# A change to a kernel

A Trainium2 kernel in Tile. Each change is traced through the code before it is run; then its result is given, and at the end why.

## The inputs

From the reference program:

~~~python
D_MODEL = 1024
BATCH = 1
SEQ = 512
DEPTH = 1
N_META = 16
SSM_WIDTH = 1024
SSM_GROUP = 16
SSM_GROUPS = SSM_WIDTH // SSM_GROUP
SSM_STATE = 64
DT_MIN = 1e-3
DT_MAX = 1e-1
HGRN_WIDTH = 1024
HGRN_HEAD_DIM = 128
HGRN_HEADS = HGRN_WIDTH // HGRN_HEAD_DIM
HGRN_CHUNK = 16
D_FF = 2816
CONV_WIDTH = 3
EPS = 1e-6
IN_COLS = SSM_WIDTH + 4 * HGRN_WIDTH + 2 * D_MODEL
GRID_W = 64
N_MEM = 256
HEAD_DIM = 64
NA_HEADS = 6
NA_WIDTH = NA_HEADS * HEAD_DIM
NA_WIN_ROWS = 8
NA_WIN_COLS = 16
RW_HEADS = 6
RW_WIDTH = RW_HEADS * HEAD_DIM
DECAY_LORA = 64
AAA_LORA = 64
GATE_LORA = 128
MEM_HEADS = 4
MEM_WIDTH = MEM_HEADS * HEAD_DIM
N_BRANCH = 3
N_EXPERTS = 16
EC_CAPACITY = 2
EXPERT_FF = 2 * D_MODEL
RMS_EPS = 1e-6
GN_EPS = 64e-5
IN_WIDTHS = (NA_WIDTH, NA_WIDTH, NA_WIDTH, RW_WIDTH, RW_WIDTH, RW_WIDTH, DECAY_LORA, AAA_LORA, GATE_LORA, MEM_WIDTH, D_MODEL, D_MODEL, D_MODEL)
D_IN = sum(IN_WIDTHS)
_drawn_inputs = setup_inputs
def setup_inputs(seed=0):
    out = dict(first_inputs(seed))
    for name, value in second_inputs(seed + 1).items():
        if name != "x":
            out[name + "_2"] = value
    return out
def setup_inputs(seed=0):
    import zlib
    import numpy as np
    out = dict(_drawn_inputs(seed))
    spreads = {}
    factors = {'ssm_lambda_re': 64.0,
     'ssm_b_re': 3.042,
     'ssm_b_im': 3.367,
     'ssm_c_re': 3.165,
     'ssm_c_im': 3.294,
     'hgrn_norm_g': 4.797,
     'ffn_norm_g': 2.764,
     'conv_b': 4.631,
     'norm_mix_g_2': 3.333,
     'norm_mem_g_2': 8.0,
     'na_rpb_2': 32.689,
     'rw_mu_w_2': 25.702,
     'rw_w2_2': 2.913,
     'rw_a0_2': 3.421,
     'rw_k_k_2': 55.52,
     'rw_k_a_2': 5.349,
     'rw_ln_g_2': 44.136,
     'rw_ln_b_2': 58.128,
     'norm_ffn_g_2': 11.905,
     'norm_final_g_2': 7.766}
    for name, (base, spread) in spreads.items():
        noise = np.random.default_rng([zlib.crc32(name.encode()), seed]).standard_normal(out[name].shape)
        drawn = base * np.exp(spread * noise) if base else spread * noise
        out[name] = jnp.asarray(drawn.astype(out[name].dtype))
    for name, factor in factors.items():
        out[name] = (out[name] * factor).astype(out[name].dtype)
    return out
~~~

## The kernel

This version passes the check below. Parts that the changes do not touch are left out, as marked.

~~~python
import math
from contextlib import ExitStack
import numpy as np
import concourse.bass as bass
import concourse.tile as tile
from concourse import mybir
F32 = mybir.dt.float32
F32R = mybir.dt.float32r
BF16 = mybir.dt.bfloat16
I32 = mybir.dt.int32
AF = mybir.ActivationFunctionType
ALU = mybir.AluOpType
AX = mybir.AxisListType
PSUM = bass.MemoryType.PSUM
DRAM = bass.MemoryType.DRAM
D = 1024
L1 = 528
LT = 516
# ... lines 19 to 25 stand in the diff
    def __enter__(self):
        k, tc = self.k, self.k.tc
        self.g = ExitStack()
        k.tp = self.g.enter_context(tc.tile_pool(name="t" + self.name, bufs=1))
        k.acc = self.g.enter_context(tc.tile_pool(name="a" + self.name, bufs=self.na, space=PSUM))
# ... lines 31 to 33 left out
class Kern:
    def __init__(self, tc, ap, ctx):
# ... lines 36 to 42 left out
        self.dr = ctx.enter_context(tc.tile_pool(name="dr", bufs=1, space=DRAM))
    def phase(self, name, acc=2, ps=4):
# ... lines 45 to 47 left out
    def nm(self, s):
        self.n += 1
        return f"{s}_{self.n}"
    def B(self, shape, tag, dt=F32):
        return self.big.tile(shape, dt, tag=tag, name=self.nm(tag))
    def T(self, shape, tag, dt=F32, bufs=1):
        return self.tp.tile(shape, dt, tag=tag, name=self.nm(tag), bufs=max(bufs, TWO.get(tag, 1)))
    def PS(self, shape, tag="ps"):
        return self.ps.tile(shape, F32, tag=tag, name=self.nm(tag))
    def ACC(self):
        return self.acc.tile([128, 2, 512], F32, tag="acc", name=self.nm("acc"))
    def ACC1(self):
        return self.acc.tile([128, 512], F32, tag="acc1", name=self.nm("acc1"))
    def consts(self):
        nc = self.nc
        self.ident = self.B([128, 128], "ident")
# ... lines 64 to 66 left out
        self.pv = self.B([128, PV_W], "pv")
# ... lines 68 to 71 left out
    def split(self, hi, lo, src, eng=None):
# ... lines 73 to 100 left out
    def dense(self, src, z, off=0, width=264):
        w = self.load_w(src, 8)
        acc = self.ACC()
# ... lines 104 to 106 left out
    def sumsq(self, srcs, n, w):
        nc = self.nc
        acc = self.ACC() if n == 2 else self.ACC1().unsqueeze(1)
        nk = len(srcs)
        for k, s in enumerate(srcs):
            sq = self.T([128, self.nw], self.nt[k % 2])
# ... lines 113 to 121 left out
        nc.scalar.activation(out, out, AF.Exp, scale=-0.5)
# ... lines 123 to 126 left out
    def rsqrt_small(self, out, x, t):
        v = self.nc.vector
        ti = t.bitcast(I32)
        oi = out.bitcast(I32)
        v.tensor_scalar(ti, x.bitcast(I32), 1, None, ALU.logical_shift_right)
        v.tensor_scalar(oi, ti, -1, 0x5F3759DF, ALU.mult, ALU.add)
        for _ in range(3):
            v.tensor_tensor(t, out, out, ALU.mult)
            v.scalar_tensor_tensor(t, t, -0.5, x, ALU.mult, ALU.mult)
            v.scalar_tensor_tensor(out, t, 1.5, out, ALU.add, ALU.mult)
    def rstd(self, srcs, n, w):
        ms = self.sumsq(srcs, n, w)
        r = self.T([128, n, w], self.nt[4])
        tmp = self.T([128, n, w], self.nt[5])
# ... lines 141 to 179 left out
        dt, mag, th, kk, r = t(), t(), t(), t(), t()
# ... lines 181 to 196 left out
        nc.scalar.activation(sh, r, AF.Sin, scale=0.5)
# ... lines 198 to 259 left out
        ps_ = slice(8 * qt, 8 * qt + 8)
# ... lines 261 to 272 left out
        for pr in range(8):
# ... lines 274 to 332 left out
        ps_ = slice(8 * qt, 8 * qt + 8)
# ... lines 334 to 427 left out
    def hgrn_head(self, h, z, yb, alt=None):
        nc = self.nc
        v = nc.vector
        W = self.ap["w_in"]
        def T(tag, shape=(128, 17, 32), dt=F32, bufs=1):
            if alt is not None and tag in alt:
                n = 1
                for d in shape[1:]:
                    n *= d
                x = alt[tag][0:shape[0], 0:n]
                if len(shape) == 3:
                    x = x.rearrange("p (a b) -> p a b", a=shape[1])
                return x
            return self.T(list(shape), tag, dt, bufs)
# ... lines 442 to 448 left out
        nc.scalar.activation(fb, accf, AF.Tanh, scale=0.5)
# ... lines 450 to 457 left out
        nc.scalar.activation(sg, accg, AF.Tanh, scale=0.5)
# ... lines 459 to 464 left out
        cum = T("hcum")
        v.tensor_tensor_scan(flat(cum), flat(self.reset), flat(lf), 0.0, ALU.mult, ALU.add)
        v.tensor_tensor(lf, cum, bc(cum[:, :, 15:16], [128, 17, 32]), ALU.subtract)
        A = T("hA")
        nc.scalar.activation(flat(A), flat(lf), AF.Exp)
        Bm = T("hB")
        nc.scalar.activation(flat(Bm), flat(lf), AF.Exp, scale=-1.0)
# ... lines 472 to 480 left out
        ko = T("hlf")
# ... lines 482 to 488 left out
        PT = self.PT[h % 2]
# ... lines 490 to 492 left out
        pt = self.PS([128, 4, 128])
# ... lines 494 to 496 left out
        pt = self.PS([128, 4, 128])
# ... lines 498 to 526 left out
        ss = T("hss", (128, 5))
# ... lines 528 to 533 left out
        rs = T("hrs", (128, 5))
# ... lines 535 to 541 left out
        pt = self.PS([128, 4, 128])
# ... lines 543 to 554 left out
        A = self.ap
# ... lines 556 to 668 left out
    def dense2(self, srcs, z, evac, nk=8):
        for i, src in enumerate(srcs):
            w = self.load_w(src, nk)
            acc = self.ACC1()
            self.mm3(acc, w, z, nk, slice(0, 512))
            evac(i, acc)
# ... lines 675 to 677 left out
        nc.vector.tensor_reduce(m, s, AX.X, ALU.max, negate=True)
        for i in range(n):
            nc.scalar.activation(s[:, i], s[:, i], AF.Exp, bias=m[:, i:i + 1], accum_out=ssum[:, i:i + 1])
    def attn_tail(self, s, n, vt, out):
        nc = self.nc
        pt = self.PS([128, n, 2, 128])
# ... lines 684 to 686 left out
        P = self.T([128, n, 2, 128], "attP", bufs=2)
# ... lines 688 to 691 left out
    def na(self, z, yh, yl):
        nc = self.nc
        v = nc.vector
        W = self.ap["w_in_2"]
        mask = self.T([128, 4, 32], "namask")
# ... lines 697 to 699 left out
        for pr in range(3):
            t = {}
            def ev(i, acc):
                x = self.T([128, 512], ("naq", "nak", "nav")[i])
                t[i] = x
                xv = x.rearrange("p (w r) -> p w r", r=8)
                av = acc.rearrange("p (r w) -> p w r", r=8)
                if i == 0:
                    nc.scalar.activation(xv, av[:, ::-1, ::-1], AF.Copy, scale=0.125)
                else:
                    nc.scalar.copy(xv, av)
# ... lines 711 to 722 left out
            for hh in range(2):
                h = 2 * pr + hh
                p0 = 64 * hh
                bt = self.T([128, 8, 48], "nabt", bufs=2)
                src = self.ap["rpb"][h]
# ... lines 728 to 753 left out
            pv = p.rearrange("p b (w r) -> p (b w) r", r=8)[:, ::-1, ::-1]
# ... lines 755 to 758 left out
    def mem_kv(self):
# ... lines 760 to 768 left out
        W = self.ap["w_mem_kv_2"]
        acc = self.ACC1().rearrange("p (j t) -> p j t", j=2)
# ... lines 771 to 774 left out
        acc = self.ACC1().rearrange("p (j t) -> p j t", j=2)
# ... lines 776 to 786 left out
    def mem_attn(self, z, yh, yl):
        nc = self.nc
        v = nc.vector
        qs = []
        def ev(i, acc):
            x = self.T([128, 512], ("naq", "nak")[i])
            nc.scalar.activation(x, acc, AF.Copy, scale=0.125)
            qs.append(x)
        self.dense2([self.ap["w_in_2"][:, 2560 + 128 * i:2688 + 128 * i] for i in range(2)], z, ev)
        for pr in range(2):
# ... lines 797 to 819 left out
            for b in range(4):
                nc.tensor.transpose(p[:, b], ot[:, b].rearrange("p h d -> p (h d)"), self.ident)
            self.split(yh[:, pr], yl[:, pr], p.rearrange("p b t -> p (b t)"))
    def rw_setup(self, z):
        nc = self.nc
        v = nc.vector
        W = self.ap["w_in_2"]
        prm = self.T([128, 8, 6], "rwprm")
        nc.sync.dma_start(prm, self.ap["rwprm"])
        self.prm = prm
        self.om = self.T([128, 3, 6], "rwom")
        v.tensor_scalar(self.om, prm[:, 0:3], -1.0, 1.0, ALU.mult, ALU.add)
        self.wa0 = self.T([128, 2, 6], "rwwa0")
        v.tensor_scalar(self.wa0, prm[:, 3:5], 0.5, None, ALU.mult)
        self.oka = self.T([128, 6], "rwoka")
        v.tensor_scalar(self.oka, prm[:, 6], -1.0, 1.0, ALU.mult, ALU.add)
        mul = self.T([128, 4], "rwmul")
        nc.sync.dma_start(mul[:, 0:2], self.ap["rwmul"])
        v.tensor_scalar(mul[:, 2:4], mul[:, 0:2], -1.0, 1.0, ALU.mult, ALU.add)
# ... lines 839 to 1101 stand in the diff
        y = self.yacc.rearrange("p a h v -> p (a h) v")
        g2 = self.T([128, 384], "rwwa2")
        nc.sync.dma_start(g2, self.ap["rwg2"])
        sg = self.T([128, 512], "x3")
        def ev(i, acc):
            nc.scalar.activation(sg, acc, AF.Tanh, scale=0.5)
            v.tensor_scalar(sg, sg, 0.5, 0.5, ALU.mult, ALU.add)
        self.dense2([self.ap["w_in_2"][:, 2432:2560]], z, ev)
        mn = self.T([128, 24], "rwmn")
# ... lines 1111 to 1117 stand in the diff
        nc.scalar.activation(sq, y, AF.Square)
        v.tensor_reduce(vr, sq, AX.X, ALU.add)
        v.tensor_scalar(vr, vr, 1.0 / 64, 64e-5, ALU.mult, ALU.add)
        self.rsqrt_small(rs, vr, t)
        v.tensor_tensor(y, y, bc(rs.unsqueeze(2), [128, 24, 64]), ALU.mult)
        for pr in range(3):
            p = self.PS([128, 4, 128])
            for a in range(4):
                nc.tensor.transpose(p[:, a], self.yacc[:, a, 2 * pr:2 * pr + 2].rearrange("p h v -> p (h v)"), self.ident)
            pg = self.PS([128, 512])
            nc.tensor.matmul(pg, g2[:, 128 * pr:128 * pr + 128], sg, start=True, stop=True)
            o = self.T([128, 512], ("x0", "x2")[pr % 2])
            v.tensor_scalar(o, p.rearrange("p a t -> p (a t)"), self.pvc("rw_ln_g", pr), self.pvc("rw_ln_b", pr), ALU.mult, ALU.add)
            v.tensor_tensor(o, o, self.bonus[:, pr], ALU.add)
            v.tensor_tensor(o, o, pg, ALU.mult)
            self.split(yh[:, pr], yl[:, pr], o)
    def merge_units(self, z, gate, wname, y, nk, tags, first):
        A = self.ap
        v = self.nc.vector
        def unit(j):
            c = slice(128 * j, 128 * j + 128)
            t = self.T([128, 512], tags[j % 2])
            def ev1(i, acc):
                self.nc.scalar.activation(t, acc, AF.Tanh, scale=0.5)
            def ev2(i, acc):
                v.scalar_tensor_tensor(t, t, 1.0, acc, ALU.add, ALU.mult)
                m = self.merged[:, j]
                if first:
                    self.nc.scalar.copy(m, t)
                else:
                    v.tensor_tensor(m, m, t, ALU.add)
            self.dense2([A["w_in_2"][:, gate + 128 * j:gate + 128 * j + 128]], z, ev1)
            self.dense2([A[wname][:, c]], y, ev2, nk)
        return [lambda j=j: unit(j) for j in range(8)]
    def second(self, x):
        nc = self.nc
        mid = ExitStack()
        mp = mid.enter_context(self.tc.tile_pool(name="mid", bufs=1))
        self.nw = 512
        xd = self.dr.tile([1024, 512], F32, name="xd")
        zh = self.B([128, 8, 512], "Z1", F32R)
        zl = self.B([128, 8, 512], "A1", F32R)
# ... lines 1160 to 1166 stand in the diff
            nc.sync.dma_start(xd.rearrange("(k p) t -> p k t", p=128), x)
            self.norm_split(x, "mix_g2", 0, 1, 512, zh, zl)
            self.mem_kv()
            self.na(z, yh, yl)
            self.mem_attn(z, mem_h, mem_l)
        with self.phase("2b", 2, 6):
            self.merged = self.B([128, 8, 512], "Z2")
            fill = self.merge_units(z, 2816, "w_branch_na_2", (yh, yl), 3, ("g0", "g0"), True)
            fill += self.merge_units(z, 4864, "w_branch_mem_2", (mem_h, mem_l), 2, ("g0", "g0"), False)
            def filler(n):
                for _ in range(n):
                    if fill:
# ... lines 1179 to 1190 stand in the diff
            self.rw_out(z, rh, rl)
            for u in self.merge_units(z, 3840, "w_branch_rw_2", (rh, rl), 3, ("g0", "g0"), False):
# ... lines 1193 to 1195 left out
    def tok_rstd(self, x, rs):
        nc = self.nc
        ss = self.T([128, 4], "mss")
        t = self.T([128, 4], "mst")
        for b in range(4):
            j = self.T([128, D], "mjunk")
            nc.scalar.activation(j, x[:, b], AF.Square, accum_out=ss[:, b:b + 1])
        nc.vector.tensor_scalar(ss, ss, 1.0 / D, EPS, ALU.mult, ALU.add)
        self.rsqrt_small(rs, ss, t)
    def moe(self, xd):
        nc = self.nc
        v = nc.vector
        A = self.ap
        with self.phase("2c", 2, 6):
# ... lines 1210 to 1223 left out
            x2 = self.B([128, 4, D], "A1")
            lg = self.PS([16, 512])
            def ev(j, acc):
                xj = self.T([128, 512], "mact", bufs=2)
                v.scalar_tensor_tensor(xj, acc, 0.5, xr[j], ALU.mult, ALU.add)
                pt = self.PS([128, 4, 128])
                for b in range(4):
                    nc.tensor.transpose(pt[:, b], xj[:, 128 * b:128 * b + 128], self.ident)
                nc.scalar.copy(x2[:, :, 128 * j:128 * j + 128], pt)
                nc.tensor.matmul(lg, wr[:, j], xj, start=(j == 0), stop=(j == 7))
# ... lines 1234 to 1239 left out
            rs = self.T([128, 4], "mrs")
# ... lines 1241 to 1264 left out
            ps_ = self.PS([128, 4, 16])
# ... lines 1266 to 1333 left out
        v.tensor_scalar(gt, a, t, 0.0, ALU.is_gt, ALU.add, accum_out=ng)
# ... lines 1335 to 1344 left out
    def experts(self, xe, tv, slot, x2, cst):
        nc = self.nc
        v = nc.vector
        A = self.ap
# ... lines 1349 to 1358 left out
        for e in range(16):
            es = slice(64 * e, 64 * e + 64)
            pb = self.PS([128, 512])
# ... lines 1362 to 1364 left out
            py = self.ACC1()
            for f in range(2):
# ... lines 1367 to 1381 left out
                pt = self.PS([128, 4, 128])
# ... lines 1383 to 1404 left out
PV_W = 0
# ... lines 1406 to 1416 left out
def layout(I):
    I = {k: np.asarray(v) for k, v in I.items()}
# ... lines 1419 to 1421 left out
    pv = np.zeros((128, PV_W), f)
# ... lines 1423 to 1444 left out
    ld = np.repeat(I["ssm_log_dt"][0].reshape(32, 2).T[:, None], 64, 1).reshape(128, 32)
# ... lines 1446 to 1456 left out
    for hh in range(16):
        sd[16 + hh, :, hh] = d[:, hh]
    o["sdd"] = sd.reshape(32, 1024)
    for n in ("w_in", "ssm_w_glu", "w_ssm_proj", "w_hgrn_proj", "w_out", "w_up", "w_down"):
        o[n] = np.ascontiguousarray(I[n][0])
    for n in ("w_in", "w_mem_kv", "w_branch_na", "w_branch_rw", "w_branch_mem", "w_out"):
        o[n + "_2"] = np.ascontiguousarray(I[n + "_2"][0])
# ... lines 1464 to 1466 left out
    mu = I["rw_mu_rkv_2"][0]
    one = lambda n: I["rw_" + n + "_2"][0]
    o["rwprm"] = np.ascontiguousarray(np.stack(
        [dk(mu[:, i]) for i in range(3)] + [dk(one("w0")), dk(one("a0")), dk(one("k_k")), dk(one("k_a")), dk(one("r_k").reshape(384))], 1))
    o["rwmul"] = np.ascontiguousarray(np.concatenate([one("mu_w"), one("mu_a")], 1).T)
    o["rwwa2"] = np.ascontiguousarray(np.concatenate([one("w2").transpose(1, 0, 2), one("a2").transpose(1, 0, 2)], 0))
    o["rwg2"] = np.ascontiguousarray(one("g2"))
    i64 = np.arange(64)
# ... lines 1475 to 1493 stand in the diff
    o["rpb"] = np.ascontiguousarray(np.stack([rp[:, :, i:i + 48] for i in range(16)], 1))
    w = np.arange(64)
    cs = np.clip(w - 8, 0, 48)
    mk = np.zeros((4, 16, 8, 32), f)
    for b in range(4):
        col = 63 - (16 * b + np.arange(16))
        key = (32, 24, 8, 0)[b] + np.arange(32)
        ok = (key[None, :] >= cs[col][:, None]) & (key[None, :] < cs[col][:, None] + 16)
        mk[b] = np.where(ok, 0.0, -1e30)[:, None]
    o["namask"] = np.ascontiguousarray(mk.reshape(4, 128, 32).transpose(1, 0, 2))
    s = np.arange(32)
    o["cmask"] = np.tile((s[:, None] <= s[None, :]).astype(np.int32), (4, 1))
    o["w_router_2"] = np.ascontiguousarray(I["w_router_2"][0])
    o["ffn_g2"] = np.ascontiguousarray(I["norm_ffn_g_2"].reshape(1, 1024))
    o["final_g2"] = np.ascontiguousarray(I["norm_final_g_2"].reshape(1, 1024))
    for n in ("gate", "up", "down"):
# ... lines 1510 to 1528 left out
~~~

## The check

Each version is built for the chip and then run in the instruction-level simulator with its race detector on. The run must end, and the outputs must be finite and agree with the reference within bounds. A version can fail by a data race, a semaphore race, a deadlock, NaN or inf, wrong values, a read of memory that it has not written, or a refusal by the build. The simulator fills memory that was never written with NaN and refuses most reads of bytes that still belong to an earlier tile. Tile gives a tile its slot at its first write; tiles of one tag take their slots in the order in which the code first writes them, while other ready work may be reordered; a deadlock over slots is found when the kernel is built.

## Change 1, to the kernel above

~~~diff
--- before.py
+++ after.py
@@ -19,7 +19,7 @@
 EPS = 1e-6
 def bc(ap, shape):
     return ap.to_broadcast(shape)
-TWO = {"rwr": 2, "rwk": 2}
+TWO = {}
 class _Phase:
     def __init__(self, k, name, acc, ps):
         self.k, self.name, self.na, self.np = k, name, acc, ps
@@ -839,263 +839,263 @@
         wa2 = self.T([128, 2, 384], "rwwa2")
         nc.sync.dma_start(wa2, self.ap["rwwa2"])
         self.wa2 = wa2
-        self.rwm = self.T([128, 5, 64], "rwmask")
+        self.rwm = self.T([128, 4, 64], "rwmask")
         nc.sync.dma_start(self.rwm, self.ap["rwmask"])
-        self.fold = self.T([128, 64], "rwfold")
-        nc.sync.dma_start(self.fold, self.ap["fold"])
         self.bd = self.T([128, 128], "rwbd")
         nc.sync.dma_start(self.bd, self.ap["bd64"])
-        self.sel = self.T([128, 2, 4], "rwsel")
-        nc.sync.dma_start(self.sel, self.ap["rwsel"])
         self.rwreset = self.T([128, 8, 64], "rwreset", BF16)
         nc.gpsimd.memset(self.rwreset, 1.0)
-        nc.gpsimd.memset(self.rwreset[0:64, :, 0:1], 0.0)
-        nc.gpsimd.memset(self.rwreset[64:128, :, 63:64], 0.0)
+        nc.gpsimd.memset(self.rwreset[:, :, 0:1], 0.0)
         sl = self.B([128, 4096], "A5")
         self.lm = [sl[:, 0:512], sl[:, 512:1024]]
         self.yacc = sl[:, 1024:2560].rearrange("p (a h v) -> p a h v", a=4, h=6)
         self.bonus = sl[:, 2560:4096].rearrange("p (a t) -> p a t", a=3)
-        lat = self.T([128, 512], "x0")
-        self.dense2([W[:, 2304:2432]], z, lambda i, acc: nc.scalar.copy(lat, acc))
+        lat = [self.T([128, 512], "x0", bufs=2), self.T([128, 512], "x0", bufs=2)]
+        def ev(i, acc):
+            nc.scalar.copy(lat[0], acc)
+            nc.scalar.copy(lat[1], acc[:, ::-1])
+        self.dense2([W[:, 2304:2432]], z, ev)
         for d in range(2):
             o = self.lm[d]
-            v.tensor_scalar(o, lat, mul[:, 2 + d:3 + d], None, ALU.mult)
-            dst, src = (slice(1, 512), slice(0, 511)) if d == 0 else (slice(0, 511), slice(1, 512))
-            v.scalar_tensor_tensor(o[:, dst], lat[:, src], mul[:, d:d + 1], o[:, dst], ALU.mult, ALU.add)
+            v.tensor_scalar(o, lat[d], mul[:, 2 + d:3 + d], None, ALU.mult)
+            v.scalar_tensor_tensor(o[:, 1:], lat[d][:, :-1], mul[:, d:d + 1], o[:, 1:], ALU.mult, ALU.add)
             nc.scalar.activation(o[0:64], o[0:64], AF.Tanh)
         t = self.B([128, 4096], "A2")
-        self.rwA = t[:, 0:2048].rearrange("p (h c t) -> p h c t", h=2, c=8)
-        self.rwB = t[:, 2048:4096].rearrange("p (h c t) -> p h c t", h=2, c=8)
-        t = self.B([128, 4096], "A3")
-        self.rwQ = t[:, 0:2048].rearrange("p (d u t) -> p d u t", d=2, u=16)
-        self.rwX = t[:, 2048:4096].rearrange("p (d u t) -> p d u t", d=2, u=16)
-        self.rwW = self.B([128, 4, 1024], "A4")
-        self.selT = self.rwW[64:68, 3, 512:768].rearrange("p (h m) -> p h m", h=2)
-        nc.sync.dma_start(self.selT, self.ap["rwselT"])
-    def rw_prep(self, pr, z):
-        nc = self.nc
-        v = nc.vector
-        g = nc.gpsimd
+        self.rwA = t[:, 0:2048].rearrange("p (b c t) -> p b c t", b=2, c=8)
+        self.rwB = t[:, 2048:4096].rearrange("p (b c t) -> p b c t", b=2, c=8)
+        self.rwQ, self.rwX = [], []
+        for n in ("A3", "A4"):
+            t = self.B([128, 4096], n)
+            self.rwQ.append(t[:, 0:3072].rearrange("p (d c t) -> p d c t", d=2, c=8))
+            self.rwX.append(t[:, 3072:4096].rearrange("p (d c t) -> p d c t", d=2, c=8))
+        zt = self.T([128, 520], "x2")
+        nc.gpsimd.memset(zt, 0.0)
+        self.rwdm = []
+        for i in range(2):
+            m = self.dr.tile([66560], F32, name=self.nm("rwdm"))
+            ds = [self.dr.tile([66560], F32, name=self.nm("rwdd")) for _ in range(2)]
+            for x in ds:
+                nc.gpsimd.dma_start(x.rearrange("(p f) -> p f", p=128), zt)
+            self.rwdm.append((m, ds))
+    def rw_mix(self, pr, z):
+        nc = self.nc
+        v = nc.vector
         W = self.ap["w_in_2"]
-        AR, BK = self.rwA, self.rwB
-        vch = self.T([128, 2, 512], "rwv")
-        mixed = {}
+        out = [[None] * 3, [None] * 3]
         def ev(i, acc):
             for hh in range(2):
                 h = 2 * pr + hh
-                xx = self.T([128, 512], "x0")
-                for d in range(2):
-                    nc.scalar.copy(xx[64 * d:64 * d + 64], acc[64 * hh:64 * hh + 64])
-                o = vch[:, hh] if i == 2 else self.T([128, 512], ("rwr", "rwk")[i], bufs=2)
+                xx = self.T([128, 512], "x0", bufs=2)
+                a = acc[64 * hh:64 * hh + 64]
+                nc.scalar.copy(xx[0:64], a)
+                nc.scalar.copy(xx[64:128], a[:, ::-1])
+                o = self.T([128, 512], ("rwr", "rwk", "rwv")[i], bufs=2)
                 v.tensor_scalar(o, xx, self.om[:, i, h:h + 1], None, ALU.mult)
-                mu = self.prm[:, i, h:h + 1]
-                v.scalar_tensor_tensor(o[0:64, 1:], xx[0:64, :-1], mu[0:64], o[0:64, 1:], ALU.mult, ALU.add)
-                v.scalar_tensor_tensor(o[64:, :-1], xx[64:, 1:], mu[64:], o[64:, :-1], ALU.mult, ALU.add)
-                mixed[i, hh] = o
+                v.scalar_tensor_tensor(o[:, 1:], xx[:, :-1], self.prm[:, i, h:h + 1], o[:, 1:], ALU.mult, ALU.add)
+                out[hh][i] = o
         self.dense2([W[:, 1152 + 384 * i + 128 * pr:1280 + 384 * i + 128 * pr] for i in range(3)], z, ev)
-        kks = []
-        ss = self.PS([128, 512])
-        for hh in range(2):
-            h = 2 * pr + hh
-            kk = self.T([128, 512], "rwkk", bufs=2)
-            v.tensor_scalar(kk, mixed[1, hh], self.prm[:, 5, h:h + 1], None, ALU.mult)
-            sq = self.T([128, 512], ("x2", "x3")[hh])
-            nc.scalar.activation(sq, kk, AF.Square)
-            nc.tensor.matmul(ss[0:4], self.sel[:, hh], sq, start=(hh == 0), stop=(hh == 1))
-            kks.append(kk)
-        s4 = self.T([4, 512], "x4")
-        rs = self.rwW[64:68, 3, 0:512]
-        t4 = self.T([4, 512], "x5")
-        v.tensor_scalar(s4, ss[0:4], 1e-24, None, ALU.max)
-        self.rsqrt_small(rs, s4, t4)
-        pc = self.T([128, 2, 8], "rwpc", bufs=2)
-        for hh in range(2):
-            h = 2 * pr + hh
-            kk, r, k = kks[hh], mixed[0, hh], mixed[1, hh]
-            pw = self.PS([128, 512])
-            pa = self.PS([128, 512])
+        return out
+    def rw_elem(self, h, r, k, vch):
+        nc = self.nc
+        v = nc.vector
+        g = nc.gpsimd
+        AR, BK = self.rwA[:, h % 2], self.rwB[:, h % 2]
+        ch = lambda t: t.rearrange("p (c t) -> p c t", c=8)
+        kk = self.T([128, 512], "rwkk")
+        v.tensor_scalar(kk, k, self.prm[:, 5, h:h + 1], None, ALU.mult)
+        sq = self.T([128, 512], "x2")
+        nc.scalar.activation(sq, kk, AF.Square)
+        pn = self.PS([128, 4, 2])
+        for b in range(4):
+            nc.tensor.matmul(pn[:, b], sq[:, 128 * b:128 * b + 128], self.bd[:, 0:128:64], start=True, stop=True)
+        s8 = self.T([128, 3, 8], "rws8")
+        v.tensor_scalar(s8[:, 0], pn.rearrange("p b d -> p (b d)"), 1e-24, None, ALU.max)
+        self.rsqrt_small(s8[:, 1], s8[:, 0], s8[:, 2])
+        bcs = self.PS([128, 512])
+        for b in range(4):
             for d in range(2):
-                c = slice(64 * h, 64 * h + 64)
-                nc.tensor.matmul(pw[64 * d:64 * d + 64], self.wa2[0:64, d, c], self.lm[d][0:64], start=True, stop=True)
-                nc.tensor.matmul(pa[64 * d:64 * d + 64], self.wa2[64:128, d, c], self.lm[d][64:128], start=True, stop=True)
-            ld = self.T([128, 512], "x2")
-            nc.scalar.activation(ld, pw, AF.Tanh, scale=0.5, bias=self.wa0[:, 0, h:h + 1])
-            av = self.T([128, 512], "x3")
-            nc.scalar.activation(av, pa, AF.Tanh, scale=0.5, bias=self.wa0[:, 1, h:h + 1])
-            w = -0.5 * math.exp(-0.5)
-            v.tensor_scalar(ld, ld, w, w, ALU.mult, ALU.add)
-            v.tensor_scalar(av, av, 0.5, 0.5, ALU.mult, ALU.add)
-            cum = self.T([128, 512], "x4")
-            rst = self.rwreset.rearrange("p c t -> p (c t)")
-            v.tensor_tensor_scan(cum[0:64], rst[0:64], ld[0:64], 0.0, ALU.mult, ALU.add)
-            v.tensor_tensor_scan(cum[64:128, ::-1], rst[64:128, ::-1], ld[64:128, ::-1], 0.0, ALU.mult, ALU.add)
-            g.tensor_tensor(ld, cum, ld, ALU.subtract)
-            P = self.T([128, 8, 64], "x5")
-            nc.scalar.activation(P.rearrange("p c t -> p (c t)"), cum, AF.Exp)
-            iP = self.T([128, 8, 64], "x6")
-            nc.scalar.activation(iP.rearrange("p c t -> p (c t)"), cum, AF.Exp, scale=-1.0)
-            nc.scalar.activation(ld, ld, AF.Exp)
-            v.tensor_copy(pc[0:64, hh], P[0:64, :, 63])
-            v.tensor_copy(pc[64:128, hh], P[64:128, :, 0])
-            bcs = self.PS([128, 512])
-            nc.tensor.matmul(bcs, self.selT[:, hh], rs, start=True, stop=True)
-            v.tensor_tensor(kk, kk, bcs, ALU.mult)
-            v.scalar_tensor_tensor(
-                AR[:, hh, :, 0:64], kk.rearrange("p (c t) -> p c t", c=8), -1.0,
-                ld.rearrange("p (c t) -> p c t", c=8), ALU.mult, ALU.mult)
-            v.tensor_tensor(AR[:, hh, :, 64:128], r.rearrange("p (c t) -> p c t", c=8), P, ALU.mult)
-            v.tensor_tensor(kk, kk, av, ALU.mult)
-            v.tensor_scalar(av, av, self.prm[:, 6, h:h + 1], self.oka[:, h:h + 1], ALU.mult, ALU.add)
-            v.tensor_tensor(k, k, av, ALU.mult)
-            for d in range(2):
-                q = slice(64 * d, 64 * d + 64)
-                ko, bo = (0, 64) if d == 0 else (64, 0)
-                v.tensor_tensor(BK[q, hh, :, ko:ko + 64], k[q].rearrange("p (c t) -> p c t", c=8), iP[q], ALU.mult)
-                v.tensor_tensor(BK[q, hh, :, bo:bo + 64], kk[q].rearrange("p (c t) -> p c t", c=8), iP[q], ALU.mult)
-            rk = self.T([128, 512], "x4")
-            g.tensor_tensor(rk, r, k, ALU.mult)
-            bdr = self.T([128, 128], "rwbdr")
-            g.tensor_tensor(bdr, self.bd, bc(self.prm[:, 7, h:h + 1], [128, 128]), ALU.mult)
-            pb = self.PS([128, 512])
-            nc.tensor.matmul(pb, bdr, rk, start=True, stop=True)
-            v.tensor_tensor(rk, pb, vch[:, hh], ALU.mult)
-            pf = self.PS([128, 512])
-            nc.tensor.matmul(pf[64 * hh:64 * hh + 64], self.fold, rk, start=True, stop=True)
-            nc.scalar.copy(self.bonus[64 * hh:64 * hh + 64, pr], pf[64 * hh:64 * hh + 64])
-        X = self.rwX
-        for i in range(2):
-            pt = self.PS([128, 8, 64])
-            for u in range(8):
-                c, hh = 4 * i + u // 2, u % 2
-                for d in range(2):
-                    q = slice(64 * d, 64 * d + 64)
-                    nc.tensor.matmul(pt[q, u], vch[q, hh, 64 * c:64 * c + 64], self.ident[q, q], start=True, stop=True)
-            for d in range(2):
-                q = slice(64 * d, 64 * d + 64)
-                nc.scalar.copy(X[q, d, 8 * i:8 * i + 8], pt[q])
-        return pc
-    def rw_inverse(self, pr):
-        nc = self.nc
-        v = nc.vector
-        AR, BK, Q = self.rwA, self.rwB, self.rwQ
-        Wt, M = (self.rwW[:, i].rearrange("p (u t) -> p u t", u=16) for i in range(2))
+                nc.tensor.matmul(
+                    bcs[64 * d:64 * d + 64, 128 * b:128 * b + 128], bc(s8[:, 1, 2 * b + d:2 * b + d + 1], [128, 64]),
+                    self.ident, start=True, stop=True)
+        pw = self.PS([128, 512])
+        pa = self.PS([128, 512])
+        c = slice(64 * h, 64 * h + 64)
+        for d in range(2):
+            nc.tensor.matmul(pw[64 * d:64 * d + 64], self.wa2[0:64, d, c], self.lm[d][0:64], start=True, stop=True)
+        for d in range(2):
+            nc.tensor.matmul(pa[64 * d:64 * d + 64], self.wa2[64:128, d, c], self.lm[d][64:128], start=True, stop=True)
+        ld = self.T([128, 512], "x2")
+        nc.scalar.activation(ld, pw, AF.Tanh, scale=0.5, bias=self.wa0[:, 0, h:h + 1])
+        av = self.T([128, 512], "x3")
+        nc.scalar.activation(av, pa, AF.Tanh, scale=0.5, bias=self.wa0[:, 1, h:h + 1])
+        w = -0.5 * math.exp(-0.5)
+        v.tensor_scalar(ld, ld, w, w, ALU.mult, ALU.add)
+        v.tensor_scalar(av, av, 0.5, 0.5, ALU.mult, ALU.add)
+        cum = self.T([128, 512], "x4")
+        v.tensor_tensor_scan(cum, self.rwreset.rearrange("p c t -> p (c t)"), ld, 0.0, ALU.mult, ALU.add)
+        g.tensor_tensor(ld, cum, ld, ALU.subtract)
+        P = AR[:, :, 64:128]
+        nc.scalar.activation(P, ch(cum), AF.Exp)
+        nc.scalar.activation(BK[:, :, 0:64], ch(cum), AF.Exp, scale=-1.0)
+        nc.scalar.copy(BK[:, :, 64:128], BK[:, :, 0:64])
+        nc.scalar.activation(AR[:, :, 0:64], ch(ld), AF.Exp)
+        pc = self.T([128, 8], "rwpc", bufs=2)
+        v.tensor_copy(pc, P[:, :, 63])
+        v.tensor_tensor(kk, kk, bcs, ALU.mult)
+        v.scalar_tensor_tensor(AR[:, :, 0:64], ch(kk), -1.0, AR[:, :, 0:64], ALU.mult, ALU.mult)
+        v.tensor_tensor(P, ch(r), P, ALU.mult)
+        v.tensor_tensor(kk, kk, av, ALU.mult)
+        v.tensor_scalar(av, av, self.prm[:, 6, h:h + 1], self.oka[:, h:h + 1], ALU.mult, ALU.add)
+        v.tensor_tensor(k, k, av, ALU.mult)
         for d in range(2):
             q = slice(64 * d, 64 * d + 64)
-            for i in range(2):
-                p = self.PS([128, 8, 64])
-                for u in range(8):
-                    c, hh = 4 * i + u // 2, u % 2
-                    nc.tensor.matmul(p[:, u], BK[q, hh, c], AR[q, hh, c, 0:64], start=True, stop=True)
-                v.tensor_tensor(Q[:, d, 8 * i:8 * i + 8], p, bc(self.rwm[:, d].unsqueeze(1), [128, 8, 64]), ALU.mult)
+            for x, o in ((k, 64 * d), (kk, 64 - 64 * d)):
+                y = BK[q, :, o:o + 64]
+                v.tensor_tensor(y, ch(x)[q], y, ALU.mult)
+        pr, hh = h // 2, h % 2
+        rk = self.T([128, 512], "x4")
+        g.tensor_tensor(rk, r, k, ALU.mult)
+        bdr = self.T([128, 128], "rwbdr")
+        g.tensor_tensor(bdr, self.bd, bc(self.prm[:, 7, h:h + 1], [128, 128]), ALU.mult)
+        pb = self.PS([128, 512])
+        nc.tensor.matmul(pb, bdr, rk, start=True, stop=True)
+        v.tensor_tensor(rk[0:64], pb[0:64], vch[0:64], ALU.mult)
+        v.tensor_tensor(rk[64:128, ::-1], pb[64:128], vch[64:128], ALU.mult)
+        pf = self.PS([128, 512])
+        nc.tensor.matmul(pf[64 * hh:64 * hh + 64], self.rwm[:, 3], rk, start=True, stop=True)
+        nc.scalar.copy(self.bonus[64 * hh:64 * hh + 64, pr], pf[64 * hh:64 * hh + 64])
+        return pc
+    def rw_head(self, h, vch, pc):
+        nc = self.nc
+        v = nc.vector
+        g = nc.gpsimd
+        AR, BK, QQ, X = self.rwA[:, h % 2], self.rwB[:, h % 2], self.rwQ[h % 2], self.rwX[h % 2]
+        qs = (slice(0, 64), slice(64, 128))
+        os = (qs[1], qs[0])
+        I2 = [self.ident[q, q] for q in qs]
+        m = self.rwm
+        def mask(i, n=4):
+            return bc(m[:, i].unsqueeze(1), [128, n, 64])
+        pM = self.PS([128, 8, 64])
+        for c in range(8):
+            for d in range(2):
+                b = 64 - 64 * d
+                nc.tensor.matmul(pM[os[d], c], AR[qs[d], c, 0:64], BK[qs[d], c, b:b + 64], start=True, stop=True)
+        Md = self.T([128, 8, 64], "m1")
+        nc.scalar.copy(Md, pM)
+        Bm = self.T([128, 8, 64], "m2")
+        v.tensor_tensor(Bm, pM, mask(2, 8), ALU.mult)
+        dm, (dD, dT) = self.rwdm[h % 2]
+        def full(t, d):
+            return t.rearrange("(c d r) -> d c r", c=8, d=2)[d, :, 0:4096].rearrange("c (t s) -> t c s", t=64)
+        def diag(t):
+            return bass.AP(tensor=t.tensor, offset=t.offset, ap=[[1040, 64], [64, 16], [1, 16]])
+        for d in range(2):
+            nc.scalar.dma_start(full(dm, d), Md[os[d]])
+        A = self.T([64, 16, 16], "rwb0")
+        g.dma_start(A, diag(dm))
+        IT = self.T([64, 16, 16], "rwb1")
+        g.memset(IT, 0.0)
+        g.memset(IT.rearrange("p a b -> p (a b)")[:, 0:256:17], 1.0)
         for i in range(2):
+            ps_ = [self.PS([128, 4, 128]), self.PS([128, 4, 128])]
+            for c in range(4):
+                for d in range(2):
+                    nc.tensor.matmul(ps_[d][:, c], BK[qs[d], 4 * i + c], AR[qs[d], 4 * i + c], start=True, stop=True)
+            cs = slice(4 * i, 4 * i + 4)
+            v.tensor_tensor(
+                QQ[:, 0, cs, 0:128].rearrange("p c (a t) -> p c a t", a=2), ps_[0].rearrange("p c (a t) -> p c a t", a=2),
+                bc(m[:, 0:2].unsqueeze(1), [128, 4, 2, 64]), ALU.mult)
+            v.tensor_tensor(QQ[:, 1, cs, 0:64], ps_[1][:, :, 0:64], mask(0), ALU.mult)
+            v.tensor_tensor(QQ[:, 1, cs, 127:63:-1], ps_[1][:, :, 64:128], mask(1), ALU.mult)
+        pv = self.PS([128, 8, 64])
+        for c in range(8):
             for d in range(2):
-                q = slice(64 * d, 64 * d + 64)
-                bp = 64 - 64 * d
-                o = slice(bp, bp + 64)
-                p = self.PS([128, 8, 64])
-                for u in range(8):
-                    c, hh = 4 * i + u // 2, u % 2
-                    nc.tensor.matmul(p[o, u], AR[q, hh, c, 0:64], BK[q, hh, c, bp:bp + 64], start=True, stop=True)
-                v.tensor_tensor(M[o, 8 * i:8 * i + 8], p[o], bc(self.rwm[o, 4].unsqueeze(1), [64, 8, 64]), ALU.mult)
-        ms = self.dr.tile([2, 2, 16, 32, 32], F32, name=self.nm("rwms"))
+                nc.tensor.matmul(pv[qs[d], c], vch[qs[d], 64 * c:64 * c + 64], I2[d], start=True, stop=True)
         for d in range(2):
-            bp = 64 - 64 * d
-            for k in range(2):
-                r = slice(bp + 32 * k, bp + 32 * k + 32)
-                src = M[r, :, 32 * k:32 * k + 32] if d == 0 else Q[r, 1, :, 32 * k:32 * k + 32]
-                nc.scalar.dma_start(ms[k, d].rearrange("u t s -> t u s"), src)
-        A = self.rwW[0:64, 2].rearrange("p (a b) -> p a b", a=32)
-        nc.scalar.dma_start(A, ms.rearrange("k d u t s -> (k d u) t s"))
-        IT = self.rwW[0:64, 3].rearrange("p (a b) -> p a b", a=32)
-        nc.gpsimd.memset(IT, 0.0)
-        nc.gpsimd.memset(IT.rearrange("p a b -> p (a b)")[:, 0:1024:33], 1.0)
-        tmp = self.rwW[64:128, 2]
-        for t in range(1, 32):
+            nc.scalar.copy(X[qs[d], d], pv[qs[d]])
+        for d in range(2):
+            p = self.PS([128, 8, 64])
+            for c in range(8):
+                nc.tensor.transpose(p[:, c], BK[qs[d], c], I2[d])
+            nc.scalar.copy(QQ[:, d, :, 128:192], p)
+        R = BK
+        for i in range(2):
+            p = self.PS([128, 4, 128])
+            for c in range(4):
+                for d in range(2):
+                    nc.tensor.matmul(p[os[d], c, 64:128], AR[qs[d], 4 * i + c, 0:64], I2[d], start=True, stop=True)
+            for c in range(4):
+                for d in range(2):
+                    nc.tensor.matmul(
+                        p[os[d], c, 0:64], QQ[qs[d], d, 4 * i + c, 0:64], X[qs[d], d, 4 * i + c], start=True, stop=True)
+            nc.scalar.copy(R[:, 4 * i:4 * i + 4], p)
+        tmp = self.T([64, 15 * 15], "rwb2")
+        for t in range(1, 16):
             x = tmp[:, 0:t * t].rearrange("p (j s) -> p j s", j=t)
             v.tensor_tensor(x, bc(A[:, t, 0:t].unsqueeze(1), [64, t, t]), IT[:, 0:t, 0:t], ALU.mult)
             v.tensor_reduce(IT[:, 0:t, t], x, AX.X, ALU.add)
-        iv = A
-        v.tensor_copy(iv.rearrange("p a b -> p b a"), IT)
-        is_ = self.dr.tile([2, 2, 2, 16, 32, 32], F32, name=self.nm("rwis"))
-        nc.scalar.dma_start(is_[0].rearrange("k d u t s -> (k d u) (t s)"), iv.rearrange("p a b -> p (a b)"))
-        nc.scalar.dma_start(is_[1].rearrange("k d u t s -> (k d u) (t s)"), IT.rearrange("p a b -> p (a b)"))
-        T = self.T([128, 16, 32], "x5")
-        nc.gpsimd.memset(Wt[96:128, :, 0:32], 0.0)
-        nc.gpsimd.memset(Wt[0:32, :, 32:64], 0.0)
+        v.tensor_copy(A.rearrange("p a b -> p b a"), IT)
+        g.dma_start(diag(dT), IT)
+        g.dma_start(diag(dD), A)
+        Dm = self.T([128, 8, 64], "m3")
+        DT = self.T([128, 8, 64], "m4")
         for d in range(2):
-            bp = 64 - 64 * d
-            for k in range(2):
-                r = slice(bp + 32 * k, bp + 32 * k + 32)
-                nc.scalar.dma_start(Wt[r, :, 32 * k:32 * k + 32], is_[1 - d, k, d].rearrange("u t s -> t u s"))
-                nc.scalar.dma_start(T[r], is_[d, k, d].rearrange("u t s -> t u s"))
-        x = self.T([128, 16, 32], "x6")
-        p = self.PS([128, 16, 32])
-        for u in range(16):
-            nc.tensor.matmul(p[64:96, u], M[96:128, u, 0:32], Wt[96:128, u, 32:64], start=True, stop=True, tile_position=(96, 64))
-            nc.tensor.matmul(p[32:64, u], M[0:32, u, 32:64], Wt[0:32, u, 0:32], start=True, stop=True, tile_position=(0, 32))
-        nc.scalar.copy(x[64:96], p[64:96])
-        nc.scalar.copy(x[32:64], p[32:64])
-        p = self.PS([128, 16, 32])
-        for u in range(16):
-            nc.tensor.matmul(p[64:96, u], T[64:96, u], x[64:96, u], start=True, stop=True, tile_position=(64, 64))
-            nc.tensor.matmul(p[32:64, u], T[32:64, u], x[32:64, u], start=True, stop=True, tile_position=(32, 32))
-        nc.scalar.copy(Wt[64:96, :, 32:64], p[64:96])
-        nc.scalar.copy(Wt[32:64, :, 0:32], p[32:64])
-    def rw_chain(self, pr, pc):
-        nc = self.nc
-        v = nc.vector
-        AR, BK, Q, X = self.rwA, self.rwB, self.rwQ, self.rwX
-        Wt = self.rwW[:, 0].rearrange("p (u t) -> p u t", u=16)
-        H = [None, None]
-        for i in range(8):
+            g.dma_start(DT[os[d]], full(dT, d))
+        for d in range(2):
+            g.dma_start(Dm[os[d]], full(dD, d))
+        def stage(lhsT, rhs):
+            p = self.PS([128, 8, 64])
+            for c in range(8):
+                for d in range(2):
+                    nc.tensor.matmul(p[os[d], c], lhsT[os[d], c], rhs[os[d], c], start=True, stop=True)
+            return p
+        XT = self.T([128, 8, 64], "m5")
+        nc.scalar.copy(XT, stage(Bm, DT))
+        S1 = self.T([128, 8, 64], "m6")
+        v.tensor_tensor(S1, stage(XT, Dm), Dm, ALU.add)
+        S2 = self.T([128, 8, 64], "m2")
+        v.tensor_tensor(S2, stage(XT, S1), Dm, ALU.add)
+        WT = self.T([128, 8, 64], "m1")
+        v.tensor_tensor(WT, stage(S2, XT), DT, ALU.add)
+        G1 = self.T([128, 8, 64], "m3")
+        for i in range(2):
+            p = self.PS([128, 4, 128])
+            for c in range(4):
+                for d in range(2):
+                    nc.tensor.matmul(p[os[d], c], WT[os[d], 4 * i + c], R[os[d], 4 * i + c], start=True, stop=True)
+            cs = slice(4 * i, 4 * i + 4)
+            v.tensor_copy(G1[:, cs], p[:, :, 64:128])
             for d in range(2):
-                c = i if d == 0 else 7 - i
-                q = slice(64 * d, 64 * d + 64)
-                bp = 64 - 64 * d
-                o = slice(bp, bp + 64)
-                us = slice(2 * c, 2 * c + 2)
-                p = self.PS([128, 4, 2, 64])
-                for hh in range(2):
-                    if H[d] is not None:
-                        nc.tensor.matmul(p[o, 0, hh], AR[q, hh, c, 0:64], H[d][q, hh], start=True, stop=False)
-                    nc.tensor.matmul(p[o, 0, hh], Q[q, d, 2 * c + hh], X[q, d, 2 * c + hh], start=(H[d] is None), stop=True)
-                rs = self.T([128, 2, 64], f"rwrh{d}", bufs=2)
-                nc.scalar.copy(rs[o], p[o, 0])
-                p2 = self.PS([128, 4, 2, 64])
-                for hh in range(2):
-                    nc.tensor.matmul(p2[o, 0, hh], Wt[o, 2 * c + hh], rs[o, hh], start=True, stop=True)
-                nc.scalar.copy(X[o, d, us], p2[o, 0])
-                pq = self.PS([128, 4, 2, 64])
-                for hh in range(2):
-                    nc.tensor.matmul(pq[:, 0, hh], BK[q, hh, c], AR[q, hh, c, 64:128], start=True, stop=True)
-                    nc.tensor.transpose(pq[:, 1, hh], BK[q, hh, c], self.ident[q, q])
-                qr = self.T([128, 2, 64], f"rwqr{d}", bufs=2)
-                v.tensor_tensor(qr, pq[:, 0], bc(self.rwm[:, 2 + d].unsqueeze(1), [128, 2, 64]), ALU.mult)
-                bt = self.T([128, 2, 64], f"rwbt{d}", bufs=2)
-                nc.scalar.copy(bt, pq[:, 1])
-                yo = slice(64 * (c % 2), 64 * (c % 2) + 64)
-                py = self.PS([128, 4, 2, 64])
-                for hh in range(2):
-                    nc.tensor.matmul(py[yo, 0, hh], qr[:, hh], X[:, d, 2 * c + hh], start=True, stop=(H[d] is None))
-                    if H[d] is not None:
-                        nc.tensor.matmul(py[yo, 0, hh], AR[q, hh, c, 64:128], H[d][q, hh], start=False, stop=True)
-                ya = self.yacc[yo, c // 2, 2 * pr:2 * pr + 2]
-                if i < 4:
-                    v.tensor_copy(ya, py[yo, 0])
-                else:
-                    v.tensor_tensor(ya, py[yo, 0], ya, ALU.add)
-                if i < 7:
-                    ph = self.PS([128, 4, 2, 64])
-                    for hh in range(2):
-                        nc.tensor.matmul(ph[q, 0, hh], bt[:, hh], X[:, d, 2 * c + hh], start=True, stop=True)
-                    h2 = self.T([128, 2, 64], f"rwh{d}", bufs=2)
-                    pcb = bc(pc[q, :, c].unsqueeze(2), [64, 2, 64])
-                    if H[d] is None:
-                        v.tensor_tensor(h2[q], ph[q, 0], pcb, ALU.mult)
-                    else:
-                        v.tensor_tensor(h2[q], ph[q, 0], H[d][q], ALU.add)
-                        v.tensor_tensor(h2[q], h2[q], pcb, ALU.mult)
-                    H[d] = h2
+                nc.scalar.copy(X[os[d], d, cs], p[os[d], :, 0:64])
+        Ph = self.T([128, 8, 64], "m5")
+        for i in range(2):
+            p = self.PS([128, 4, 128])
+            for c in range(4):
+                for d in range(2):
+                    nc.tensor.matmul(p[qs[d], c], G1[os[d], 4 * i + c], QQ[os[d], d, 4 * i + c, 64:192], start=True, stop=True)
+            cs = slice(4 * i, 4 * i + 4)
+            v.tensor_tensor(Ph[:, cs], p[:, :, 64:128], mask(3), ALU.add)
+            v.tensor_tensor(AR[0:64, cs, 0:64], p[0:64, :, 0:64], AR[0:64, cs, 64:128], ALU.add)
+            v.tensor_tensor(AR[64:128, cs, 0:64], p[64:128, :, 0:64], AR[64:128, cs, 127:63:-1], ALU.add)
+        H = self.T([128, 8, 64], "m6")
+        for i in range(7):
+            p = self.PS([128, 64])
+            for d in range(2):
+                nc.tensor.matmul(p[qs[d]], QQ[:, d, i, 128:192], X[:, d, i], start=True, stop=(i == 0))
+                if i:
+                    nc.tensor.matmul(p[qs[d]], Ph[qs[d], i], H[qs[d], i], start=False, stop=True)
+            nc.scalar.activation(H[:, i + 1], p, AF.Copy, scale=pc[:, i:i + 1])
+        p = self.PS([128, 4, 64])
+        for c in range(8):
+            y = p[64 * (c % 2):64 * (c % 2) + 64, c // 2]
+            n = 0
+            for d in range(2):
+                i = c if d == 0 else 7 - c
+                nc.tensor.matmul(y, QQ[:, d, i, 64:128], X[:, d, i], start=(d == 0), stop=(d == 1 and i == 0))
+                if i:
+                    nc.tensor.matmul(y, AR[qs[d], i, 0:64], H[qs[d], i], start=False, stop=(d == 1))
+        nc.scalar.copy(self.yacc[:, :, h], p)
     def rw_out(self, z, yh, yl):
         nc = self.nc
         v = nc.vector
@@ -1111,7 +1111,7 @@
         vr = self.T([128, 24], "rwvr")
         t = self.T([128, 24], "rwvt")
         rs = self.T([128, 24], "rwvs")
-        sq = self.rwA.rearrange("p h c t -> p (h c t)")[:, 0:1536].rearrange("p (a v) -> p a v", v=64)
+        sq = self.rwA.rearrange("p b c t -> p (b c t)")[:, 0:1536].rearrange("p (a v) -> p a v", v=64)
         v.tensor_reduce(mn, y, AX.X, ALU.add)
         v.tensor_scalar(mn, mn, 1.0 / 64, None, ALU.mult)
         v.tensor_tensor(y, y, bc(mn.unsqueeze(2), [128, 24, 64]), ALU.subtract)
@@ -1160,7 +1160,7 @@
         z = (zh, zl)
         a6r = self.B([128, 4096], "A6", F32R)
         yh, yl = (a6r[:, 1536 * i:1536 * i + 1536].rearrange("p (k t) -> p k t", k=3) for i in range(2))
-        mem_h = mp.tile([128, 2, 512], F32R, tag="memh", name="memh")
+        mem_h = a6r[:, 3072:4096].rearrange("p (k t) -> p k t", k=2)
         mem_l = mp.tile([128, 2, 512], F32R, tag="meml", name="meml")
         with self.phase("2a", 2, 6):
             self.nt = ("n0", "n1", "n2", "n3", "n4", "n5", "n6")
@@ -1179,12 +1179,13 @@
                         fill.pop(0)()
             self.rw_setup(z)
             for pr in range(3):
-                pc = self.rw_prep(pr, z)
-                filler(2)
-                self.rw_inverse(pr)
-                filler(2)
-                self.rw_chain(pr, pc)
-                filler(2)
+                mixed = self.rw_mix(pr, z)
+                for hh in range(2):
+                    h = 2 * pr + hh
+                    pc = self.rw_elem(h, *mixed[hh])
+                    filler(1)
+                    self.rw_head(h, mixed[hh][2], pc)
+                    filler(2)
             b6 = self.B([128, 4096], "A6", F32R)
             rh, rl = (b6[:, 1536 * i:1536 * i + 1536].rearrange("p (k t) -> p k t", k=3) for i in range(2))
             filler(99)
@@ -1475,19 +1476,12 @@
     up = (i64[:, None] < i64[None, :]).astype(f)
     eye = np.eye(64, dtype=f)
     dup = lambda x: np.concatenate([x, x], 0)
-    o["rwmask"] = np.ascontiguousarray(np.stack(
-        [dup(up), dup(up.T), dup(up + eye), dup(up.T + eye), np.concatenate([up, up.T], 0)], 1))
+    blk = (i64[:, None] // 16 > i64[None, :] // 16).astype(f)
+    o["rwmask"] = np.ascontiguousarray(np.stack([dup(up), dup(up + eye), dup(blk), dup(eye)], 1))
     bd = np.zeros((128, 128), f)
     bd[:64, :64] = 1
     bd[64:, 64:] = 1
     o["bd64"] = bd
-    sel = np.zeros((128, 2, 4), f)
-    for d in range(2):
-        for hh in range(2):
-            sel[64 * d:64 * d + 64, hh, 2 * d + hh] = 1
-    o["rwsel"] = sel
-    o["rwselT"] = np.ascontiguousarray(sel.transpose(2, 1, 0))
-    o["fold"] = dup(eye)
     o["memT"] = np.ascontiguousarray(I["mem_2"][0].T)
     rp = np.zeros((6, 15, 64), f)
     rp[:, :, 16:47] = I["na_rpb_2"][0]
~~~

### Trace

1. The diff, hunk by hunk.
   - `TWO` becomes empty.
   - `rw_setup`: masks go from 5 to 4. `fold`, `sel`, `selT` go. The reset tile zeroes column 0 of every chunk. `lat` is a forward and a reversed tile of tag x0 (bufs=2). `rwQ`/`rwX` live in A3 and A4, one per head parity. Six DRAM tiles of 66560 floats are added, four of them zeroed.
   - `rw_mix`, `rw_elem`, `rw_head` replace prep, inverse and chain, with tags m1 to m6, rwb0 to rwb2 and rws8.
   - `rw_out` renames a view. `mem_h` moves into a6r columns 3072:4096. The head loop and the host masks change.

2. Are the views in bounds? `rwQ` takes 2·8·192 = 3072 floats and `rwX` 2·8·64 = 1024, so 4096 is exact. `mem_h` takes 2·512 = 1024 after the 3072 of yh and yl. A6's next tile b6 is first written in `rw_out`, after the `filler` calls have issued the last reader of yh and mem_h. These fit.

3. Direction 1 now runs in reversed time. `nc.scalar.copy(xx[64:128], a[:, ::-1])` reverses r, k and v, and `lat[1]` does the same for the LoRA input. The shift `o[:, 1:]` from `xx[:, :-1]` then serves both halves. The scan resets at column 0 of each chunk, and `P[:, :, 63]` is the chunk's total decay for both. The bonus is put back by `rk[64:128, ::-1]`, whose inputs are pb and vch, not rk itself; the matmul that reads rk precedes pb. Consistent.

4. Norm: `pn[:, b]` is [128 tokens, 2], with `bd[:, 0:128:64]` selecting columns 0 and 64, one per direction. s8 column 2b+d therefore holds block b, direction d. The `bcs` matmul broadcasts that column as a 64-wide stationary operand against the identity, giving s8[n] on all 64 rows. All 4·2 blocks are written before kk is multiplied by bcs.

5. BK layout: `for x, o in ((k, 64 * d), (kk, 64 - 64 * d))` puts k at 0:64 and kk at 64:128 for d=0, and the opposite for d=1. After `BK.T AR`, k rows sit on qs[d] and kk rows on os[d]. X holds v on qs[d], and later u on os[d]. Both halves of X are written before the H loop reads `X[:, d, i]` at full height.

6. DRAM diagonals: 66560 = 16·4160, each unit using 4096 and padding 64. The step 1040 is 16·64+16, so partition p = 4·(2c+d)+block, and 4·1040 = 4160 reaches the next unit. The last offset in a unit is 3120+975 = 4095, so padding is never read through `diag`. Could off-diagonal zeros be missing from dD or dT? `zt` has 520 columns, 128·520 = 66560, so every float was zeroed in setup and later writes touch only diagonals. dm is written whole by `full(dm, d)` for both d before `diag(dm)` reads.

7. Are those DRAM exchanges ordered, given that completion on a queue is not FIFO? Writer and reader name one tensor: `diag` is built with `tensor=t.tensor, offset=t.offset`, and Tile derives the waits from the accesses. The Trainium skill requires the completion semaphore between dependent DMAs, which those dependencies call for. Six untagged tiles in a bufs=1 pool could share a slot only if they shared a tag; each has its own name from `nm`. The printed lines do not settle the default tag further.

8. Small inverse, t=1: x = A[1,0]·IT[0,0], so IT[0,1] = A[1,0]. For t=15, x has 225 floats, exactly the width of rwb2. Only A[t, 0:t] is used, so the unmasked upper part of Md never enters. It is finite: cum is at worst about −0.61·64 = −39, and exp(39) is about 1e17. `A` becomes D, and IT goes to dT as D transposed.

9. Block inverse: XT = Bm.T·DT = (DB)ᵀ. S1 = D+XD, S2 = D+X·S1, and `stage(S2, XT)` + DT is the transpose of D+XD+X²D+X³D. Four 16-blocks make X nilpotent of order 4, so the series is complete.

10. Slots, one per tag. Md to WT on m1: Md is read by the DMAs whose result leads to WT. Bm to S2 on m2: Bm's last read makes XT. Dm to G1 on m3: Dm's last read makes S2. XT to Ph on m5 and S1 to H on m6: the same order. Every later first write depends on work after the earlier tile's last read, so no cycle appears. Across heads, order is also monotone.

11. `R = BK` overwrites BK. The QQ matmuls, pM and both transposes read BK earlier in code order, and the loop that fills R reads AR, QQ, X and I2, not BK. AR[…,0:64] is rewritten after the last alpha read. The reversed r comes from `AR[64:128, cs, 127:63:-1]`, 64 elements, disjoint from the output, and matches QQ's reversed columns.

12. PSUM: two acc1 banks plus six ps. In elem, at most pn, bcs, pw, pa, pb, pf are wanted. In stages, d=0 and d=1 outputs lie in different quadrants and take one row half each. `QQ` uses a separate tile per d. In the final y, between the d=0 and d=1 AR matmuls stands the K=128 matmul, and each column's group ends before its neighbour's start clears the bits. For c=0, d=0 starts and d=1, i=7 stops; for c=7, d=1, i=0 stops on the QQ matmul. H[:, 0] is never read.

13. State: H' = pc·(btᵀX + PhᵀH), with Ph = I + αᵀWᵀ·kk from G1 and `mask(3)`, which is dup(eye) in the new stack. This equals the old (bt·X + H)·pc with u split into its H part. AR' = r + G1ᵀqr is the matching output term.

14. Space per partition, in bytes: added x0 2048, m tags 12288, rwb 2948, rws8 96 and x2 32. Removed are x5 and x6 4096, rwkk 2048, the rwrh to rwh tags 8192, masks about 544, and memh 4096. The total falls. x0 is asked for with bufs=2, and in `rw_out` with 1; whether the builder minds is not printed.

15. No step ends in a fault. The riskiest access is the raw `diag` view of DRAM, closed by the same tensor and offset as `full`. Remaining doubt lies in builder rules (mixed bufs on x0, default tags). The forecast is a pass.

Verdict before the run: it passes the check (chance of passing: 75 in 100).

### Result

The version was refused by the build.

~~~text
AssertionError: In a pool, same tags must have the same bufs, align_bytes and offset, but bufs 1 != 2 or align_bytes 32 != 32 or offset None != None for x0
  line 1520, in kernel: k.second(k.first())
  line 1192, in second: self.rw_out(z, rh, rl)
  line 1129, in rw_out: o = self.T([128, 512], ("x0", "x2")[pr % 2])
  line 54, in T: return self.tp.tile(shape, dt, tag=tag, name=self.nm(tag), bufs=max(bufs, TWO.get(tag, 1)))
~~~

## Trying a fix

Step 14 left this open: `x0` is asked for with `bufs=2` by `lat` and `xx`, but with 1 by `o` in `rw_out`, at `pr` 0. The message's 1 is that line, its 2 the pool's record; align_bytes 32 and offset None agree. This repair asks for 2 at `x0` while `x2` keeps 1.

~~~diff
--- before.py
+++ after.py
@@ -1127,5 +1127,5 @@
             pg = self.PS([128, 512])
             nc.tensor.matmul(pg, g2[:, 128 * pr:128 * pr + 128], sg, start=True, stop=True)
-            o = self.T([128, 512], ("x0", "x2")[pr % 2])
+            o = self.T([128, 512], ("x0", "x2")[pr % 2], bufs=2 - pr % 2)
             v.tensor_scalar(o, p.rearrange("p a t -> p (a t)"), self.pvc("rw_ln_g", pr), self.pvc("rw_ln_b", pr), ALU.mult, ALU.add)
             v.tensor_tensor(o, o, self.bonus[:, pr], ALU.add)
~~~

The expression gives 2 for `x0` at `pr` 0 and 2, and 1 for `x2` at `pr` 1, so both tags keep one count. No slot or byte is added, since `x0` already has two slots. The other tags printed for this phase agree. The refusal came while the code was traced, so slot order, the DRAM tiles' default tags, races and the values of the new block inverse are still untested; those carry the remaining risk. Chance of passing: 80 in 100.

The patched version failed with a data race.

~~~text
PsumBankConflict: PSUM bank conflict (core 0): PE WRITE(ps_2447_15073) and the earlier PE WRITE(ps_2447_15073) both use PSUM bank 5, partitions 64-95, and nothing orders them: the earlier instruction is PE instruction #9170 and engine PE is only synchronized with PE instructions through #9165. PSUM collision: two Tensor Engine matmuls from different row tiles (stationary operands at SBUF partitions 0 and 64, tiling mode 64x64) write the same PSUM bank quadrant (partitions 64-127 and 64-127) without ordering. The PE array runs different row tiles of one tiling mode concurrently; on trn2 this is NRT error 1004 (PSUM_COLLISION) at 4 or more fp32 columns per matmul and silently wrong sums at 1-2 columns. Order the two with a semaphore wait, or put them on different banks. (neuron-cc's scheduler fences such pairs, in a pass concourse does not run; Tile serializes the accesses to each PSUM bank.)
[cut]
~~~

### A second try, on top of the first

The first fault is gone; another that it hid now shows. Two TensorE writes of one tile, `ps_2447`, reach bank 5 at partitions 64-127 from stationary operands at partitions 0 and 64. Among the printed matmuls only the last loop of `rw_head` does this. At `c` = 1, `y` is partitions 64-127: d=0, i=1 uses `AR[qs[0], i, 0:64]`, and d=1, i=6 uses `AR[qs[1], i, 0:64]`. Step 12 took the K=128 matmul between them for an order, but the message counts no such order and the tile supplies only queue order. At `c` = 0 only d=1 uses AR, which fits 64-127 coming first. The change set this off by summing both directions in one `p`. Each direction needs its own PSUM tile, with the sum taken by VectorE; `pw` and `pa`, `ps_` and the transposes already keep row tiles apart.

~~~diff
--- before.py
+++ after.py
@@ -1087,14 +1087,14 @@
                     nc.tensor.matmul(p[qs[d]], Ph[qs[d], i], H[qs[d], i], start=False, stop=True)
             nc.scalar.activation(H[:, i + 1], p, AF.Copy, scale=pc[:, i:i + 1])
-        p = self.PS([128, 4, 64])
+        py = [self.PS([128, 4, 64]), self.PS([128, 4, 64])]
         for c in range(8):
-            y = p[64 * (c % 2):64 * (c % 2) + 64, c // 2]
-            n = 0
             for d in range(2):
+                y = py[d][64 * (c % 2):64 * (c % 2) + 64, c // 2]
                 i = c if d == 0 else 7 - c
-                nc.tensor.matmul(y, QQ[:, d, i, 64:128], X[:, d, i], start=(d == 0), stop=(d == 1 and i == 0))
+                nc.tensor.matmul(y, QQ[:, d, i, 64:128], X[:, d, i], start=True, stop=(i == 0))
                 if i:
-                    nc.tensor.matmul(y, AR[qs[d], i, 0:64], H[qs[d], i], start=False, stop=(d == 1))
-        nc.scalar.copy(self.yacc[:, :, h], p)
+                    nc.tensor.matmul(y, AR[qs[d], i, 0:64], H[qs[d], i], start=False, stop=True)
+        nc.scalar.copy(self.yacc[:, :, h], py[0])
+        v.tensor_tensor(self.yacc[:, :, h], py[1], self.yacc[:, :, h], ALU.add)
     def rw_out(self, z, yh, yl):
         nc = self.nc
~~~

Each tile of `py` now takes 64-row operands from one half only, beside K=128 matmuls, as the H loop already does per quadrant. Every group starts and stops before the next one of its quadrant, so clearing bits loses no sum. Two of the six ps slots are held, as `ps_` already needs, and the add reads one PSUM operand. All columns of both tiles are written. Later races, the reused DRAM tiles and the values remain the risk, since the message is cut. Chance of passing: 80 in 100.

The patched version passed the check.

The run confirms both patches together; it was the simulator's, not a chip's. It tested neither hunk alone. The patch cures both faults: the `bufs` agree, and the two row tiles write separate banks. "Each direction needs its own PSUM tile" is too strong, since the message also allows a semaphore wait. Given up is the sum of both directions in one PSUM tile, for a second `ps` slot and a VectorE add. The printed code shows no further place to mend.

## Why change 1 failed

The assertion states the rule: within a pool, tiles of one tag must be declared with the same `bufs`. Every `self.T` call goes to the phase pool `self.tp`, and `rw_out` runs in phase "2b" like `rw_setup` and `rw_mix`. Before the change `lat` and `xx` also left `bufs` out, so all requests for the tag agreed.

The second rule is that TensorE writes from different row tiles of one tiling mode into one PSUM bank and quadrant need an order that the queue does not give. The Trainium skill's page on PSUM has such a pair raise a collision, and Tile adds nothing beyond queue order between two matmuls that write one tile. The old `rw_chain` took a new `py` for each chunk and direction, so its `AR[q, ...]` operands in one tile came from one half of the partitions.

On a chip. The build refuses this version, so no program exists and nothing reaches a chip.

The trace in hindsight. Step 14 met the first fault and let it go: "whether the builder minds is not printed." Step 15 kept it as "Remaining doubt" and forecast a pass. The code did hint at the rule: the kernel before the change carried `TWO = {"rwr": 2, "rwk": 2}` and a `max` in `T`, which lifts every request for a tag to one count.

The rest of step 14's byte list holds up: 12288 for m1 to m6 is right, rwb0 to rwb2 take 1024 + 1024 + 900 = 2948 before padding, and the removed mask bytes are 256 + 256 + 32 = 544. It only leaves out rwpc, which shrinks by 64 bytes.

Step 12 is where the second fault was missed. It looked at the `has_written` bits and at how the groups start and stop, and counted the K=128 matmul as a separation of the two half-height ones. The first repaired run refuted that.

Steps 6, 9 and 11 hold.

To carry over. When a change gives a tag a new `bufs`, list every request for that tag in the same pool, including those in functions the diff does not touch and those picked by an index such as `("x0", "x2")[pr % 2]`, and check that all pass the same count. When matmuls write one PSUM tile, also list the start partition and the height of each stationary operand: two different row tiles of one tiling mode must not write one bank and quadrant without an order between them, and the race detector does not count a K=128 matmul in between as such an order. A K=128 matmul beside 64-row operands from one half only, as in each tile of `py`, passed the check.
